# A change to a kernel

A Trainium2 kernel in raw Bass. Each change is traced through the code before it is run; then its result is given, and at the end why.

## The inputs

From the reference program:

~~~python
D_MODEL = 1024
BATCH = 1
SEQ = 4096
DEPTH = 1
DEC_BATCH = 8
DEC_SEQ = 4
PAST_LEN = 4096
PAGE_SIZE = 128
D_MIX = D_MODEL
POOL_W = D_MIX // 2
POOL_WINDOWS = (2, 4, 8, 16)
POOL_GROUPS = len(POOL_WINDOWS)
POOL_GC = POOL_W // POOL_GROUPS
POOL_HIST = max(POOL_WINDOWS) - 1
ATTN_W = D_MIX - POOL_W
HEAD_DIM = 64
N_HEADS = ATTN_W // HEAD_DIM
D_IN = 2 * POOL_W + 4 * ATTN_W + N_HEADS
Q_BLOCK = 128
EPS = 1e-6
ATTN_SCALE = 1.0 / math.sqrt(HEAD_DIM)
kernel_name = "hymba_pool_fox_decode_step"
_drawn_inputs = setup_inputs
def setup_inputs(seed: int = 0) -> dict:
    key = jax.random.key(seed)
    ks = jax.random.split(key, 16)
    n_pages = PAST_LEN // PAGE_SIZE
    n_used = DEC_BATCH * n_pages
    n_phys = (5 * n_used) // 4
    x_prompt = jax.random.normal(ks[0], (BATCH, SEQ, D_MODEL), jnp.float32)
    x_sample = jax.random.normal(ks[1], (DEC_BATCH, DEC_SEQ, D_MODEL), jnp.float32)
    cache_k = jax.random.normal(ks[2], (DEPTH, n_phys, PAGE_SIZE, N_HEADS, HEAD_DIM), jnp.float32)
    cache_v = jax.random.normal(ks[3], (DEPTH, n_phys, PAGE_SIZE, N_HEADS, HEAD_DIM), jnp.float32)
    cache_logf = jax.nn.log_sigmoid(1.0 + jax.random.normal(ks[4], (DEPTH, n_phys, PAGE_SIZE, N_HEADS), jnp.float32))
    state_pool = jax.random.normal(ks[5], (DEPTH, DEC_BATCH, POOL_HIST, POOL_W), jnp.float32)
    page_table = jax.random.permutation(ks[6], n_phys)[:n_used].reshape(DEC_BATCH, n_pages).astype(jnp.int32)
    norm_w = 1.0 + 0.05 * jax.random.normal(ks[7], (DEPTH, D_MODEL), jnp.float32)
    w_in = jax.random.normal(ks[8], (DEPTH, D_MODEL, D_IN), jnp.float32) * D_MODEL ** -0.5
    b_forget = 1.0 + 0.5 * jax.random.normal(ks[9], (DEPTH, N_HEADS), jnp.float32)
    pool_w = jax.random.normal(ks[10], (DEPTH, POOL_GROUPS, POOL_GC, POOL_GC), jnp.float32) * POOL_GC ** -0.5
    pool_scale = 1.0 + 0.1 * jax.random.normal(ks[11], (DEPTH, POOL_W), jnp.float32)
    w_out = jax.random.normal(ks[12], (DEPTH, D_MIX, D_MODEL), jnp.float32) * D_MIX ** -0.5
    norm_f = 1.0 + 0.05 * jax.random.normal(ks[13], (D_MODEL,), jnp.float32)
    return {"x_prompt": x_prompt, "x_sample": x_sample, "cache_k": cache_k, "cache_v": cache_v,
            "cache_logf": cache_logf, "state_pool": state_pool, "page_table": page_table,
            "norm_w": norm_w, "w_in": w_in, "b_forget": b_forget, "pool_w": pool_w,
            "pool_scale": pool_scale, "w_out": w_out, "norm_f": norm_f}
def setup_inputs(seed=0):
    import zlib
    import numpy as np
    out = dict(_drawn_inputs(seed))
    spreads = {}
    factors = {}
    for name, (base, spread) in spreads.items():
        noise = np.random.default_rng([zlib.crc32(name.encode()), seed]).standard_normal(out[name].shape)
        drawn = base * np.exp(spread * noise) if base else spread * noise
        out[name] = __import__('jax').numpy.asarray(drawn.astype(out[name].dtype))
    for name, factor in factors.items():
        out[name] = (out[name] * factor).astype(out[name].dtype)
    return out
~~~

## The kernel

This version passes the check below. Parts that the changes do not touch are left out, as marked.

~~~python
from contextlib import ExitStack
import concourse.bass as bass
from concourse import mybir
F32 = mybir.dt.float32
F32R = mybir.dt.float32r
BF16 = mybir.dt.bfloat16
I32 = mybir.dt.int32
U32 = mybir.dt.uint32
ALU = mybir.AluOpType
ACT = mybir.ActivationFunctionType
AX_X = mybir.AxisListType.X
P = 128
D = 1024
KC = D // P
W = 512
CH = W // P
H = 8
HD = 64
SEQ = 4096
TILE = 512
NT = SEQ // TILE
TT = TILE // P
NBLK = SEQ // P
DB, DS = 8, 4
NS = DB * DS
NPAGE = 32
PAGE = 128
# ... lines 28 to 42 left out
    def sb(self, name, shape, dt=F32):
        return self.ctx.enter_context(self.nc.sbuf_tensor(f"{self.prefix}_{name}", list(shape), dt))
    def ps(self, name, shape, dt=F32):
        return self.ctx.enter_context(self.nc.psum_tensor(f"{self.prefix}_{name}", list(shape), dt))
    def sem(self, name):
        self.sems.append(self.nc.alloc_semaphore(f"{self.prefix}_{name}"))
        return self.sems[-1]
class Chain:
    def __init__(self, eng, sem, base=0):
        self.eng, self.sem, self.base, self.n = eng, sem, base, 0
    def link(self, ins):
        self.n += 1
        ins.then_inc(self.sem, 1)
        self.eng.wait_ge(self.sem, self.base + self.n)
# ... lines 57 to 60 left out
def phase_project(nc, io, keep):
# ... lines 62 to 67 left out
    with ExitStack() as ctx:
# ... lines 69 to 73 left out
        h_t = m.sb("h_t", [P, KC, TILE])
# ... lines 75 to 102 left out
        lf_cols = m.sb("lf_cols", [P, NBLK, H])
# ... lines 104 to 108 left out
        const_loaded = m.sem("const_loaded")
# ... lines 110 to 139 left out
        f_turned_evac = m.sem("f_turned_evac")
# ... lines 141 to 152 left out
        ends_stored = m.sem("ends_stored")
# ... lines 154 to 160 left out
        def _(sp):
            def load_w(c):
                if c >= SLOTS:
                    sp.wait_ge(w_low_dve, c - SLOTS + 1)
                rows = w_in[c * P:(c + 1) * P]
# ... lines 166 to 174 left out
            sp.dma_start(b_col[:], io["b_forget"].rearrange("l h -> h l"), allow_slow_non_contiguous=True).then_inc(const_loaded, 16)
            sp.dma_start(b_row[:], io["b_forget"].to_broadcast([NS, H])).then_inc(const_loaded, 16)
            sp.wait_ge(s_evac, 3)
            sp.dma_start(io["q_s"], s_rows[:, 0]).then_inc(s_out, 16)
            sp.dma_start(io["k_sample"].rearrange("l b t h d -> (l b t) (h d)"), s_rows[:, 1]).then_inc(s_out, 16)
            sp.dma_start(io["v_sample"].rearrange("l b t h d -> (l b t) (h d)"), s_rows[:, 2]).then_inc(s_out, 16)
            sp.wait_ge(s_f, 4)
            sp.dma_start(io["logf_sample"].rearrange("l b t h -> (l b t) h"), fs[:, 3]).then_inc(s_out, 16)
            def super_tile(s, more):
# ... lines 184 to 188 left out
                sp.dma_start(io["h_t"][bass.ds(s, 1)].rearrange("a p k t -> p (a k) t"), h_t[:]).then_inc(h_t_stored, 16)
# ... lines 190 to 198 left out
                sp.dma_start(io["f_rows"][:, :, bass.ds(s * TILE, TILE)], f_parts[:].bitcast(F32)).then_inc(f_neg_stored, 16)
                for t in range(TT):
                    sp.wait_ge(v_evac, s * TT + (TT + t + 1))
                    sp.dma_start(v_out[bass.ds(s * TILE + t * P, P)], v_rows[:, t % 2]).then_inc(v_rows_stored[t % 2], 16)
                    for tk in K_TILES[t]:
                        sp.wait_ge(k_rows_evac, s * TT + (tk + 3))
# ... lines 205 to 214 stand in the diff
                sp.wait_ge(parts_stored[i], 16 * (2 * CH // PARTS * NT + 1))
            sp.wait_ge(f_neg_stored, 16 * (NT + 1))
# ... lines 217 to 220 left out
        def _(pool):
# ... lines 222 to 227 left out
            pool.sem_inc(f_turned_evac, 1)
# ... lines 229 to 238 left out
            nc.gpsimd.affine_select(out=keep["ident"][:], in_=keep["ident"][:], compare_op=ALU.not_equal,
                                    fill=1.0, base=0, pattern=[[-1, P]], channel_multiplier=1).then_inc(pool_const, 1)
            def rms_of(n, count, chain):
                pool.wait_ge(squares_ready, count)
                rows = NS if n == TT else P
                out = rms[0:rows, n:n + 1]
                chain.link(nc.gpsimd.tensor_tensor(out, squares[0:rows, n:n + 1], eps_sum[0:rows], ALU.add))
                nc.gpsimd.tensor_tensor(out, out, minus_half[0:rows], ALU.pow).then_inc(rms_ready, 1)
# ... lines 247 to 346 left out
            chain.link(nc.vector.tensor_reduce(f_sel[:], keep["ident"][:].rearrange("p (g r) -> p r g", g=4)[:, 32 - H:32], AX_X, ALU.add))
# ... lines 348 to 438 left out
        def _(pe):
            def turn(src, count, g, done):
                rows = src.shape[0]
# ... lines 442 to 445 left out
                    last = nc.tensor.transpose(tp[:, c, 0:rows], src[:, c], keep["ident"][0:rows, 0:rows])
# ... lines 447 to 452 left out
            for c in range(KC):
                pe.wait_ge(w_low_dve, c + 1)
                for n in range(3):
                    cols = slice(n * W, (n + 1) * W)
# ... lines 457 to 467 left out
            def super_tile(s, more):
                pe.wait_ge(h_split, s * SPLITS + TT)
                for u in range(2 * CH):
# ... lines 471 to 474 left out
                    cols = slice(u * P, (u + 1) * P)
# ... lines 476 to 481 left out
                    if u == 1:
                        pe.wait_ge(f_evac, s + 1)
                        pe.wait_ge(f_turned_evac, s + 1)
                        for c in range(KC):
                            rows = slice(c % 4 * 32, c % 4 * 32 + 32)
# ... lines 487 to 508 left out
                                last = nc.tensor.transpose(ft_ps[:, n], f_log[:, n * P:(n + 1) * P], keep["ident"][0:H, 0:H])
# ... lines 510 to 512 left out
                            last = nc.tensor.transpose(kt_ps[:, tk % 2, c * P:(c + 1) * P], k_stage[:, c, tk * P:(tk + 1) * P], keep["ident"][:])
# ... lines 514 to 518 left out
    def __init__(self, sem, per, credit=0):
        self.sem, self.per, self.credit = sem, per, credit
# ... lines 521 to 523 left out
def phase_attend(nc, io, keep):
    NB = H * NT
    KCHUNK = 1024
    NKC = SEQ // KCHUNK
    AHEAD = 7
    LATE = 2
    QUADS = 3
    STEPS = 2 * QUADS
    RING = 2 * STEPS
    SUMS = 6
    BIAS0 = HD + 1
# ... lines 535 to 543 stand in the diff
        return b // NT
    def row(b):
        return b % NT
    quad_base = [sum(row(a) + 1 for a in range(b)) for b in range(NB + 1)]
# ... lines 548 to 551 left out
    last_step = [2 * quad_base[b + 1] - 1 for b in range(NB)]
    unit_base = [TT * quad_base[b] for b in range(NB + 1)]
    NGROUP = NQUAD // QUADS
# ... lines 555 to 558 left out
    def starting(g):
        return [b for b in range(NB) if start_group[b] == g]
    def ending(g):
        return [b for b in range(NB) if end_group[b] == g]
    def most_units(g):
        return 4 * QUADS if g >= quad_base[NT] // QUADS and any(on_diagonal(QUADS * g + i) for i in range(QUADS)) else 4 * QUADS + 1
    units_by = [0] * NGROUP
    for g in reversed(range(NGROUP)):
        if starting(g + 1):
            units_by[g] = unit_base[starting(g + 1)[-1] + 1] + LATE
# ... lines 569 to 582 stand in the diff
        b = block_of[k // TT]
        u = k - unit_base[b]
        return b, u // (row(b) + 1), u % (row(b) + 1)
# ... lines 586 to 605 left out
    with ExitStack() as ctx:
        m = Alloc(nc, ctx, "at")
        k_all = [m.sb(f"k_all{i}", [P, SEQ], F32R) for i in range(2)]
        k_one = [m.sb(f"k_one{i}", [P, SEQ], F32R) for i in range(2)]
        v = m.sb("v", [P, 2, NBLK, HD])
        q_all = m.sb("q_all", [P, AHEAD, TILE], F32R)
        q_top = m.sb("q_top", [P, AHEAD, TILE], F32R)
        q_one = m.sb("q_one", [P, AHEAD, TILE], F32R)
# ... lines 614 to 623 left out
        base = m.sb("base", [P, H, NT])
# ... lines 625 to 628 left out
        st = m.ps("st", [P, 2, 2, TILE])
        o_ps = m.ps("o_ps", [P, 2, TILE])
# ... lines 631 to 636 stand in the diff
        v_loaded = [m.sem(f"v_loaded{i}") for i in range(2)]
        q_loaded = [m.sem(f"q_loaded{i}") for i in range(AHEAD)]
# ... lines 639 to 643 left out
        st_ready = m.sem("st_ready")
# ... lines 645 to 650 left out
        o_copied = m.sem("o_copied")
        o_stored = [m.sem(f"o_stored{i}") for i in range(2)]
# ... lines 653 to 658 stand in the diff
                rows, cols = slice(h % 2 * HD, (h % 2 + 1) * HD), slice(c * KCHUNK, (c + 1) * KCHUNK)
                high, low = (io["k_parts"][f, h // 2, rows, cols] for f in range(2))
# ... lines 661 to 677 stand in the diff
                sp.dma_start(k_one[h % 2][BIAS0:MINUS].bitcast(F32), io["f_rows"][h]).then_inc(bias_loaded[h % 2], 16)
            def load_v(h):
                if h >= 2:
                    sp.wait_ge(pv_done, last_step[(h - 1) * NT - 1] + 1)
                sp.dma_start(v[:, h % 2], v_rows[:, :, h]).then_inc(v_loaded[h % 2], 16)
            def store_o(b):
                h, j = head(b), row(b)
                sp.wait_ge(o_copied, b + 1)
                for half in range(2):
                    dst = io["attn_t"][half, h // 2, h % 2 * HD:(h % 2 + 1) * HD, j * TILE:(j + 1) * TILE]
                    sp.dma_start(dst, o_out[half * HD:(half + 1) * HD, b % 2]).then_inc(o_stored[b % 2], 16)
            def store_den(b):
                h, j = head(b), row(b)
# ... lines 691 to 706 stand in the diff
                load_k(1, c)
            q_next = AHEAD
            for g in range(NGROUP):
                for b in (ending(g - 1) if g >= 1 else []):
                    store_o(b)
# ... lines 712 to 718 stand in the diff
                if 1 <= head(b) < H - 1 and 0 <= part <= NKC:
                    if part == 0:
                        load_bias(head(b) + 1)
                        load_v(head(b) + 1)
# ... lines 723 to 732 left out
        def _(pool):
# ... lines 734 to 736 left out
            nc.gpsimd.affine_select(out=tri[:, TILE - P:TILE], in_=tri[:, TILE - P:TILE], compare_op=ALU.is_ge, fill=-BIG, base=0,
                                    pattern=[[-1, P]], channel_multiplier=1).then_inc(tri_ready, 1)
            nc.gpsimd.affine_select(out=keep_t[:], in_=keep_t[:], compare_op=ALU.is_ge, fill=0.0, base=0,
                                    pattern=[[1, P]], channel_multiplier=-1).then_inc(tri_ready, 1)
# ... lines 741 to 773 left out
        def _(act):
            def copy_shift(b, first):
                act.wait_ge(shift_spread, b + 1)
                act.wait_ge(q_loaded[b % AHEAD], (b // AHEAD + 1) * 80)
                nc.scalar.activation(q_one[HD:HD + 1, b % AHEAD], st[HD:HD + 1, 0, b - first], ACT.Copy).then_inc(shift_copied, 1)
            def copy_o(b):
                act.wait_ge(pv_done, last_step[b] + 1)
                if b >= 2:
                    act.wait_ge(o_stored[b % 2], b // 2 * 32)
                nc.scalar.activation(o_out[:, b % 2], o_ps[:, b % 2], ACT.Copy).then_inc(o_copied, 1)
            def exps(s):
# ... lines 785 to 788 left out
                act.wait_ge(st_ready, s + 1)
                if s >= RING:
                    act.wait_ge(pv_done, s - RING + 1)
                    act.wait_ge(summed, (s - RING) // 2 + 1)
                if c < j:
                    nc.scalar.activation(probs[:, s % RING], st[:, s % 2], ACT.Exp, bias=bias).then_inc(exp_done, 1)
                    return
                for half in range(2):
# ... lines 797 to 802 stand in the diff
            for g in range(NGROUP):
                for b in (ending(g - 1) if g >= 1 else []):
# ... lines 805 to 812 left out
        def _(dve):
            n_setup = [0]
            def link(ins):
# ... lines 816 to 828 stand in the diff
            link(nc.vector.tensor_tensor(f_pre[:], f_pre[:], keep["f_tot"][:], ALU.subtract))
            link(nc.vector.tensor_tensor(f_spread[:], f_pre[:].unsqueeze(1).to_broadcast([H, H, NT]),
                                         keep["ident"][0:H, 0:H].unsqueeze(2).to_broadcast([H, H, NT]), ALU.mult))
            link(nc.vector.tensor_copy(ident_r[:], keep["ident"][:]))
# ... lines 833 to 838 left out
            def unit(k):
# ... lines 840 to 843 left out
                if c == row(b):
                    nc.vector.tensor_tensor_reduce(out=mx[:, n % 2, 0:width], in0=mx[:, n % 2, 0:width], in1=tri[:, TILE - width:TILE], scale=1.0,
                                                   scalar=NO_MAX, op0=ALU.add, op1=ALU.max,
                                                   accum_out=max_parts[:, b % AHEAD, t, c:c + 1]).then_inc(bank_done, 1)
                    return
                nc.vector.tensor_reduce(max_parts[:, b % AHEAD, t, c:c + 1], mx[:, n % 2, 0:width], AX_X, ALU.max).then_inc(bank_done, 1)
# ... lines 850 to 859 left out
            def combine(b):
                h, j = head(b), row(b)
                dve.wait_ge(bank_done, bank_of["unit", unit_base[b + 1] - 1] + 1)
                if b >= 2:
                    dve.wait_ge(shift_spread, b - 1)
                nc.vector.tensor_reduce(shift_w[:, b % 2, :, HD], max_parts[:, b % AHEAD, :, 0:j + 1], AX_X, ALU.max, negate=True).then_inc(shift_ready, 1)
# ... lines 866 to 911 left out
        def _(pe):
# ... lines 913 to 938 left out
            def scores(s, half):
# ... lines 940 to 955 left out
                if half == 1:
                    last.then_inc(st_ready, 1)
# ... lines 958 to 975 left out
            def total(b):
# ... lines 977 to 983 left out
                for t in range(TT):
# ... lines 985 to 992 stand in the diff
                for k in units_after(g, 0):
                    unit(k)
                for place in range(2 * STEPS):
# ... lines 996 to 1012 left out
def phase_gates(nc, io, keep):
    NW = 3 * W
    DEN = H * SEQ // P
    HALO = 16
    WSLOTS = 4
    with ExitStack() as ctx:
# ... lines 1019 to 1021 left out
        h_t = m.sb("h_t", [P, KC, TILE])
# ... lines 1023 to 1031 left out
        early = m.sb("early", [P, CH, HALO])
# ... lines 1033 to 1055 left out
        const_loaded = m.sem("const_loaded")
# ... lines 1057 to 1064 left out
        setup = m.sem("setup")
# ... lines 1066 to 1086 left out
        def _(sp):
            sp.dma_start(norm_col[:], io["norm_w"].rearrange("l (c p) -> p (l c)", p=P), allow_slow_non_contiguous=True).then_inc(norm_loaded, 16)
            sp.dma_start(den, io["den"].rearrange("h (a t) -> (h a) t", t=DEN)).then_inc(den_loaded, 16)
            for c in range(KC):
                if c >= WSLOTS:
                    sp.wait_ge(w_low_dve, c - WSLOTS + 1)
                rows = w_in[c * P:(c + 1) * P]
# ... lines 1094 to 1125 left out
        def _(pool):
# ... lines 1127 to 1131 left out
            for g, w in enumerate(WINDOWS):
                old, new = band_hist[:, g].rearrange("p (b t) -> p b t", b=DB), band_new[:, g].rearrange("p (b t) -> p b t", b=DB)
                steps = [lambda: nc.gpsimd.memset(old, 1.0 / w), lambda: nc.gpsimd.memset(new, 1.0 / w)]
                steps += [lambda o=o, a=a, p=p, k=k: nc.gpsimd.affine_select(out=o, in_=o, compare_op=ALU.is_ge, fill=0.0,
                                                                           base=a, pattern=p, channel_multiplier=k)
# ... lines 1137 to 1182 left out
            def link(ins):
                n_setup[0] += 1
                ins.then_inc(setup, 1)
                dve.wait_ge(setup, n_setup[0])
# ... lines 1187 to 1213 left out
                    last = nc.vector.tensor_tensor(band_new[:, g], band_new[:, g], keep["ident"][0:NS, 0:NS], ALU.subtract)
# ... lines 1215 to 1340 left out
                last = nc.tensor.transpose(last_ps[:, g * P:(g + 1) * P], u_t[:, g, HALO + TILE - HIST:], keep["ident"][:])
            last.then_inc(last_turned, 1)
def phase_merge(nc, io, keep):
    UNIT = 2 * P
    A0, A1, GATE, POOL, INV = range(5)
    with ExitStack() as ctx:
# ... lines 1347 to 1366 left out
        const_loaded = m.sem("const_loaded")
# ... lines 1368 to 1371 left out
        setup = m.sem("setup")
# ... lines 1373 to 1468 left out
        def _(dve):
# ... lines 1470 to 1483 left out
            def split_mix(g, b, chain):
                dve.wait_ge(raw_loaded[b], g * 96 + 96)
                dve.wait_ge(acc_done.sem, acc_done.at(g, 2 * b + 2 - TT))
                r, high, low = raw[:, b], mix_high[:, b], mix_low[:, b]
# ... lines 1488 to 1530 left out
        def _(pe):
# ... lines 1532 to 1536 left out
            for c in range(KC):
                pe.wait_ge(w_split, c + 1)
                for half in range(2):
                    cols = slice(half * W, (half + 1) * W)
# ... lines 1541 to 1543 left out
            def super_tile(g, first=False):
                for t in range(TT):
# ... lines 1546 to 1551 left out
                    for half in range(2):
                        cols = slice(half * W, (half + 1) * W)
# ... lines 1554 to 1560 left out
def phase_decode(nc, io, keep):
    HB = DB // 2
    PG = 2
    STEP = PG * PAGE
    RING = 4
    STEPS = NPAGE // PG
    PAST = NPAGE * PAGE
    LOADED = HB // 2 * PG * 16
    R = HB * H * DS
    SETUP_ZERO = 3
    SETUP_TURNED = 6
    LF_TURN_AFTER = 3
    LF_SUM_AFTER = 7
    with ExitStack() as ctx:
# ... lines 1575 to 1578 left out
        lf_rows = m.sb("lf_rows", [P, NPAGE, R])
# ... lines 1580 to 1584 left out
        after = m.sb("after", [P, NPAGE])
# ... lines 1586 to 1598 left out
        qs = m.sb("qs", [NS, W])
        ks = m.sb("ks", [NS, W])
        vs = m.sb("vs", [NS, W])
        lfs = m.sb("lfs", [NS, H])
        q_blocks = m.sb("q_blocks", [P, DB, CH, H * DS])
        ks_t = m.sb("ks_t", [P, CH, NS])
        later = m.sb("later", [P, PAGE])
        mask_s = m.sb("mask_s", [NS, NS])
        upto_s = m.sb("upto_s", [NS, NS])
        sel = m.sb("sel", [NS, 2, R])
        sel_t = m.sb("sel_t", [P, 2, NS])
# ... lines 1610 to 1622 stand in the diff
        page_loaded_pool = [m.sem(f"page_loaded_pool{k}") for k in range(RING)]
        page_free = [m.sem(f"page_free{k}") for k in range(RING)]
        lf_gathered = m.sem("lf_gathered")
# ... lines 1626 to 1631 stand in the diff
        lf_ready = m.sem("lf_ready")
        lf_chain = m.sem("lf_chain")
        spread_ready = m.sem("spread_ready")
        after_done = m.sem("after_done")
        after_ready = m.sem("after_ready")
# ... lines 1637 to 1660 left out
        def load_step(eng, sequences, loaded, n):
            half, kind, st = n // (2 * STEPS), n // STEPS % 2, n % STEPS
            cache = (io["cache_k"], io["cache_v"])[kind]
            rows = cache[0].rearrange("n t h d -> t n (h d)")
            if n >= RING:
                eng.wait_ge(page_free[n % RING], n // RING)
            for b in sequences:
                for g in range(PG):
# ... lines 1669 to 1674 stand in the diff
        block = ctx.enter_context(nc.Block())
        @block.sync
# ... lines 1677 to 1704 stand in the diff
            chain.link(nc.gpsimd.affine_select(out=ms, in_=ms, compare_op=ALU.is_ge, fill=-BIG, base=0, pattern=[[-DS, DB], [-1, DS]], channel_multiplier=1))
            chain.link(nc.gpsimd.affine_select(out=ms, in_=ms, compare_op=ALU.is_ge, fill=-BIG, base=DS - 1, pattern=[[DS, DB], [0, DS]], channel_multiplier=-1))
            chain.link(nc.gpsimd.memset(us, -1.0))
            chain.link(nc.gpsimd.affine_select(out=us, in_=us, compare_op=ALU.is_ge, fill=0.0, base=0, pattern=[[DS, DB], [1, DS]], channel_multiplier=-1))
            nc.gpsimd.affine_select(out=us, in_=us, compare_op=ALU.is_ge, fill=0.0, base=0, pattern=[[-DS, DB], [0, DS]], channel_multiplier=1).then_inc(new_masks_built, 1)
            for n in range(RING, 4 * STEPS):
# ... lines 1711 to 1716 stand in the diff
                    if g >= 2:
                        act.wait_ge(sc_done, g - 1)
# ... lines 1719 to 1724 stand in the diff
                    g = half * STEPS + st
                    if g >= RING:
                        act.wait_ge(pt_done, g - RING + 1)
                    nc.scalar.activation(probs[:, g % RING], s[:, st * STEP:(st + 1) * STEP], ACT.Exp, bias=shift[:],
                                         accum_out=sums[:, st:st + 1]).then_inc(exp_done, 1)
        @block.vector
# ... lines 1731 to 1736 stand in the diff
                last = nc.vector.tensor_copy(sel[:, half].rearrange("p (b h q) -> p b h q", b=HB, h=H),
                                             tokens.unsqueeze(2).to_broadcast([NS, HB, H, DS]))
            start.link(last)
            start.link(nc.vector.tensor_copy(head_sel[:].rearrange("p (b h q) -> p b h q", b=HB, h=H),
                                             ident[0:H, 0:H].unsqueeze(1).unsqueeze(3).to_broadcast([H, HB, H, DS])))
            assert start.n == SETUP_ZERO
# ... lines 1743 to 1752 stand in the diff
                if half:
                    dve.wait_ge(after_done, half)
                nc.vector.tensor_reduce(lf_total[:], lf_pages[:, half].rearrange("p (t h) -> p h t", h=H), AX_X, ALU.add).then_inc(lf_chain, 1)
                dve.wait_ge(lf_chain, n + 1)
                nc.vector.tensor_tensor(lf_spread[:].rearrange("p (b h q) -> p b h q", b=HB, h=H),
                                        lf_total[:].unsqueeze(1).unsqueeze(3).to_broadcast([P, HB, H, DS]),
                                        in_block[:].unsqueeze(2).unsqueeze(3).to_broadcast([P, HB, H, DS]), ALU.mult).then_inc(spread_ready, 1)
            def copy_after(half):
                dve.wait_ge(after_done, half + 1)
                nc.vector.tensor_copy(after[:], after_ps).then_inc(after_ready, 1)
            dve.wait_ge(later_built, 1)
            dve.wait_ge(lf_chain, 1)
            nc.vector.tensor_tensor(later_parts[:], later[:].rearrange("p (b g) -> p b g", b=HB),
                                    in_block[:].unsqueeze(2).to_broadcast([P, HB, NPAGE]), ALU.mult).then_inc(lf_chain, 1)
            dve.wait_ge(lf_chain, 2)
            nc.vector.tensor_reduce(later_page[:], later_parts[:].rearrange("p b g -> p g b"), AX_X, ALU.add).then_inc(lf_chain, 1)
            dve.wait_ge(const_loaded, 64)
# ... lines 1770 to 1776 left out
            nc.vector.tensor_copy(lfs_rows[:].rearrange("p (b h q) -> p b h q", b=HB, h=H),
                                  lfs[:].unsqueeze(1).unsqueeze(3).to_broadcast([NS, HB, H, DS]))
            nc.vector.tensor_copy(ks_t[:], qk_ps[:, CH * NS:].rearrange("p (c t) -> p c t", c=CH))
# ... lines 1780 to 1790 stand in the diff
                        dve.wait_ge(sc_done, g - 1)
                    for b in range(HB):
                        dve.wait_ge(kt_done, g * 8 + 2 * b + 2)
                        nc.vector.tensor_copy(k_t[:, g % 2, b, 2:4].rearrange("p c t -> p (c t)"), kt[:, (2 * b + 1) % 4]).then_inc(kt_evac_dve, 1)
                    nc.vector.nop().then_inc(page_free[k_step(half, st) % RING], 1)
                def evac_scores(st):
                    g = half * STEPS + st
                    dve.wait_ge(sc_done, g + 1)
                    cols = s[:, st * STEP:(st + 1) * STEP]
                    for i in range(PG):
                        page = st * PG + i
                        last = nc.vector.tensor_scalar(s[:, page * PAGE:(page + 1) * PAGE], sc[:, g % 2, i * PAGE:(i + 1) * PAGE], after[:, page:page + 1], None, ALU.add)
                        last.then_inc(sc_evac, 1)
# ... lines 1804 to 1811 stand in the diff
                nc.vector.tensor_copy(s[:, PAST:], new_ps).then_inc(new_evac, 1)
                nc.vector.tensor_reduce(max_parts[:, STEPS:], new_ps, AX_X, ALU.max).then_inc(max_chain, 1)
# ... lines 1814 to 1818 left out
                for st in range(STEPS):
                    g = half * STEPS + st
                    dve.wait_ge(pt_done, g + 1)
                    if st >= 2:
                        n = v_step(half, st - 2)
                        dve.wait_ge(page_free[n % RING], n // RING + 1)
                    nc.vector.tensor_copy(probs_t[:, g % 2].rearrange("p i r -> p (i r)"), kt[:, g % 2, 0:PG * R]).then_inc(pt_copied, 1)
# ... lines 1826 to 1831 left out
                dve.wait_ge(page_free[n % RING], n // RING + 1)
# ... lines 1833 to 1843 left out
        def _(pe):
            ident = keep["ident"]
            def turn_lf(half):
                pe.wait_ge(lf_gathered, 32)
                if half:
# ... lines 1849 to 1856 stand in the diff
                pe.wait_ge(spread_ready, half + 1)
                if half:
                    pe.wait_ge(after_ready, half)
                nc.tensor.matmul(after_ps, lf_spread[:], later_page[:], start=True, stop=True).then_inc(after_done, 1)
            def turn(half, st):
# ... lines 1862 to 1864 left out
                for b in range(HB):
                    for pair, evac in enumerate((kt_evac_act, kt_evac_dve)):
                        if g * HB + b >= 2:
                            pe.wait_ge(evac, g * HB + b - 1)
                        bank = kt[:, (2 * b + pair) % 4].rearrange("p (c t) -> p c t", c=2)
# ... lines 1870 to 1895 left out
            def weigh(half, st):
# ... lines 1897 to 1904 left out
                last.then_inc(page_free[n % RING], 1)
            pe.wait_ge(const_loaded, 64)
            pe.wait_ge(setup, SETUP_ZERO)
            for n, rows in enumerate((qs, ks)):
                for c in range(CH):
                    nc.tensor.transpose(qk_ps[:, (n * CH + c) * NS:(n * CH + c + 1) * NS], rows[:, c * P:(c + 1) * P], ident[0:NS, 0:NS])
# ... lines 1911 to 1924 stand in the diff
                if half:
# ... lines 1926 to 1934 left out
                nc.tensor.transpose(pn_ps, probs_new[:], ident[:]).then_inc(new_turned, 1)
# ... lines 1936 to 1955 left out
            "ident": m.sb("ident", [P, P]),
# ... lines 1957 to 1969 left out
_OUTS = [("y_prompt", (1, SEQ, D)), ("y_sample", (DB, DS, D)),
         ("k_prompt", (1, 1, SEQ, H, HD)), ("v_prompt", (1, 1, SEQ, H, HD)),
# ... lines 1972 to 1978 stand in the diff
    import numpy as _np
# ... lines 1980 to 1983 left out
    arrays, io = {}, {}
# ... lines 1985 to 1987 left out
        io[name] = nc.dram_tensor(f"in_{name}_dram", a.shape, _mybir.dt.from_np(a.dtype), kind="ExternalInput").ap()
    for name, shape in _OUTS:
        io[name] = nc.dram_tensor(f"out_{name}_dram", shape, F32, kind="ExternalOutput").ap()
    for name, shape in _SCRATCH:
        io[name] = nc.dram_tensor(f"scratch_{name}", shape, F32, kind="Internal").ap()
# ... lines 1993 to 1995 left out
~~~

## The check

Each version is built for the chip and then run in the instruction-level simulator with its race detector on. The run must end, and the outputs must be finite and agree with the reference within bounds. A version can fail by a data race, a semaphore race, a deadlock, NaN or inf, wrong values, a read of memory that it has not written, or a refusal by the build. The simulator fills memory that was never written with NaN and refuses most reads of bytes that still belong to an earlier tile. The race detector takes semaphore waits and drains, with what follows from them, as order. Queue order serves between TensorE's matmuls and transposes, except in the row-tile case below; on another engine it does not order a compute instruction's write after an earlier compute instruction's read, whatever the distance. It also counts as data races, when nothing orders them, two engines on one PSUM bank and 32-partition quadrant, reads included; two matmuls from different row tiles of one tiling mode into one bank and quadrant; and two Pool instructions in which different Q7 cores both read or both write the same 16 partitions, the cores being counted from each operand's start partition. A wait on an engine's compute instruction covers its earlier compute instructions. Most reads of SBUF or PSUM bytes last written under another tensor's name are refused, padding included.

## Change 1, to the kernel above

~~~diff
--- before.py
+++ after.py
@@ -205,10 +205,14 @@
                         sp.dma_start(k_out[bass.ds(s * TILE + tk * P, P)], k_rows[:, tk % 2]).then_inc(k_rows_stored[tk % 2], 16)
             with sp.Fori(0, NT - 1) as s:
                 super_tile(s, True)
+            logf_out = io["logf_prompt"].rearrange("l b (g p) h -> p (l b g) h", p=P)
+            early = (NT - 1) * TT
+            sp.wait_ge(f_turned_evac, NT)
+            sp.dma_start(logf_out[:, 0:early], lf_cols[:, 0:early]).then_inc(ends_stored, 16)
             super_tile(NT - 1, False)
             sp.wait_ge(f_turned_evac, NT + 1)
-            sp.dma_start(io["logf_prompt"].rearrange("l b (g p) h -> p (l b g) h", p=P), lf_cols[:]).then_inc(ends_stored, 16)
-            sp.wait_ge(ends_stored, 16)
+            sp.dma_start(logf_out[:, early:NBLK], lf_cols[:, early:NBLK]).then_inc(ends_stored, 16)
+            sp.wait_ge(ends_stored, 32)
             sp.wait_ge(s_out, 64)
             sp.wait_ge(h_t_stored, 16 * NT)
             for i in range(PARTS):
@@ -535,9 +539,8 @@
     KR = HD + 3
     MINUS = HD + 5
     KM = HD + 7
-    ROWS_READY = 7
-    SPREAD_READY = 12
-    MASKS_READY = 15
+    SPREAD_READY = 5
+    MASKS_READY = 8
     NO_MAX = -3.0e38
     KEEP = 3.0e38
     def head(b):
@@ -569,14 +572,14 @@
         if g + 1 < NGROUP:
             units_by[g] = max(units_by[g], units_by[g + 1] - most_units(g + 1))
         units_by[g] = min(units_by[g], unit_base[NB])
-    EARLY = units_by[0] - most_units(0)
+    EARLY = unit_base[starting(0)[-1] + 1] + LATE
     assert EARLY >= unit_base[starting(0)[-1] + 1]
     def units_in(g):
         return range(units_by[g - 1] if g else EARLY, units_by[g])
     def units_after(g, place):
         units = units_in(g)
         if len(units) > 2 * STEPS:
-            return units[place:place + 1]
+            return units[place * len(units) // (2 * STEPS + 1):(place + 1) * len(units) // (2 * STEPS + 1)]
         places = [1 + i * 2 * STEPS // len(units) for i in range(len(units))]
         return [k for k, p in zip(units, places) if p == place]
     def unit_at(k):
@@ -631,6 +634,8 @@
         mx = m.ps("mx", [P, 2, TILE])
         setup = m.sem("setup")
         setup_pe = m.sem("setup_pe")
+        rows_first = m.sem("rows_first")
+        rows_later = m.sem("rows_later")
         tri_ready = m.sem("tri_ready")
         k_loaded = [[m.sem(f"k_loaded{i}_{c}") for c in range(NKC)] for i in range(2)]
         bias_loaded = [m.sem(f"bias_loaded{i}") for i in range(2)]
@@ -653,6 +658,17 @@
         den_stored = [m.sem(f"den_stored{i}") for i in range(2)]
         v_rows = io["v_prompt"].rearrange("l b (g p) h d -> p (l b g) h d", p=P)
         block = ctx.enter_context(nc.Block())
+        def load_q(eng, b):
+            h, j, n = head(b), row(b), b % AHEAD
+            if b >= AHEAD:
+                eng.wait_ge(st_ready, last_step[b - AHEAD] + 1)
+            rows, cols = slice(h % 2 * HD, (h % 2 + 1) * HD), slice(j * TILE, (j + 1) * TILE)
+            high, low = (io["q_parts"][f, h // 2, rows, cols] for f in range(2))
+            eng.dma_start(q_top[0:HD, n].bitcast(F32), high).then_inc(q_loaded[n], 16)
+            eng.dma_start(q_top[MINUS:KM, n].bitcast(F32), io["f_rows"][h, 2:4, cols]).then_inc(q_loaded[n], 16)
+            eng.dma_start(q_all[0:HD, n].bitcast(F32), high).then_inc(q_loaded[n], 16)
+            eng.dma_start(q_all[HD:P, n].bitcast(F32), high).then_inc(q_loaded[n], 16)
+            eng.dma_start(q_one[0:HD, n].bitcast(F32), low).then_inc(q_loaded[n], 16)
         @block.sync
         def _(sp):
             def load_k(h, c):
@@ -661,17 +677,6 @@
                 sp.dma_start(k_one[h % 2][0:HD, cols].bitcast(F32), high).then_inc(k_loaded[h % 2][c], 16)
                 sp.dma_start(k_all[h % 2][0:HD, cols].bitcast(F32), high).then_inc(k_loaded[h % 2][c], 16)
                 sp.dma_start(k_all[h % 2][HD:P, cols].bitcast(F32), low).then_inc(k_loaded[h % 2][c], 16)
-            def load_q(b):
-                h, j, n = head(b), row(b), b % AHEAD
-                if b >= AHEAD:
-                    sp.wait_ge(st_ready, last_step[b - AHEAD] + 1)
-                rows, cols = slice(h % 2 * HD, (h % 2 + 1) * HD), slice(j * TILE, (j + 1) * TILE)
-                high, low = (io["q_parts"][f, h // 2, rows, cols] for f in range(2))
-                sp.dma_start(q_top[0:HD, n].bitcast(F32), high).then_inc(q_loaded[n], 16)
-                sp.dma_start(q_top[MINUS:KM, n].bitcast(F32), io["f_rows"][h, 2:4, cols]).then_inc(q_loaded[n], 16)
-                sp.dma_start(q_all[0:HD, n].bitcast(F32), high).then_inc(q_loaded[n], 16)
-                sp.dma_start(q_all[HD:P, n].bitcast(F32), high).then_inc(q_loaded[n], 16)
-                sp.dma_start(q_one[0:HD, n].bitcast(F32), low).then_inc(q_loaded[n], 16)
             def load_bias(h):
                 if h >= 2:
                     sp.wait_ge(st_ready, last_step[(h - 1) * NT - 1] + 1)
@@ -691,16 +696,17 @@
                 sp.wait_ge(bank_done, bank_of["den", b] + 1)
                 dst = io["den"][h, j * TILE:(j + 1) * TILE].rearrange("(t p) -> t p", t=TT)
                 sp.dma_start(dst, den_out[0:P:32, b % 2]).then_inc(den_stored[b % 2], 16)
-            sp.wait_ge(setup, ROWS_READY)
+            load_k(0, 0)
             load_bias(0)
-            load_q(0)
-            for c in range(NKC):
+            load_q(sp, 0)
+            load_k(0, 1)
+            load_q(sp, 2)
+            load_v(0)
+            for c in range(2, NKC):
                 load_k(0, c)
-                load_q(c + 1)
-                if c == 0:
-                    load_v(0)
+                load_q(sp, c + 1)
             for b in range(NKC + 1, AHEAD):
-                load_q(b)
+                load_q(sp, b)
             load_bias(1)
             load_v(1)
             for c in range(NKC):
@@ -712,7 +718,7 @@
                 for b in (ending(g - 2) if g >= 2 else []):
                     store_den(b)
                 while q_next < NB and end_group[q_next - AHEAD] <= g - 1:
-                    load_q(q_next)
+                    load_q(sp, q_next)
                     q_next += 1
                 b = block_of[QUADS * g]
                 part = g - start_group[head(b) * NT + 3]
@@ -797,6 +803,17 @@
                     at = (2 * (s % 2) + half) * P
                     last = nc.scalar.activation(probs[:, s % RING, half, at:TILE], st[:, s % 2, half, at:TILE], ACT.Exp, bias=bias)
                 last.then_inc(exp_done, 1)
+            const = io["const_rows"]
+            slots = AHEAD * TILE
+            top_flat, one_flat = (t[:].rearrange("p n t -> p (n t)").bitcast(F32) for t in (q_top, q_one))
+            act.dma_start(k_one[0][HD:HD + 1].bitcast(F32), const[0:1]).then_inc(rows_first, 16)
+            act.dma_start(k_one[0][MINUS:KM].bitcast(F32), const[1:2].to_broadcast([KM - MINUS, SEQ])).then_inc(rows_first, 16)
+            act.dma_start(top_flat[HD:HD + 1], const[2:3, 0:slots]).then_inc(rows_first, 16)
+            act.dma_start(top_flat[BIAS0:MINUS], const[0:1, 0:slots].to_broadcast([MINUS - BIAS0, slots])).then_inc(rows_first, 16)
+            load_q(act, 1)
+            act.dma_start(one_flat[BIAS0:KR], const[0:1, 0:slots].to_broadcast([KR - BIAS0, slots])).then_inc(rows_later, 16)
+            act.dma_start(k_one[1][HD:HD + 1].bitcast(F32), const[0:1]).then_inc(rows_later, 16)
+            act.dma_start(k_one[1][MINUS:KM].bitcast(F32), const[1:2].to_broadcast([KM - MINUS, SEQ])).then_inc(rows_later, 16)
             act.wait_ge(setup, MASKS_READY)
             for b in starting(0):
                 copy_shift(b, 0)
@@ -816,13 +833,6 @@
                 n_setup[0] += 1
                 ins.then_inc(setup, 1)
                 dve.wait_ge(setup, n_setup[0])
-            for t in k_one:
-                link(nc.vector.memset(t[HD:P].bitcast(F32), -1.0))
-                link(nc.vector.memset(t[HD:HD + 1].bitcast(F32), 1.0))
-            link(nc.vector.memset(q_top[HD:P].bitcast(F32), 1.0))
-            link(nc.vector.memset(q_top[HD:HD + 1].bitcast(F32), 0.0))
-            link(nc.vector.memset(q_one[HD:P].bitcast(F32), 1.0))
-            assert n_setup[0] == ROWS_READY
             link(nc.vector.memset(shift_w[:].bitcast(F32), 0.0))
             link(nc.vector.memset(f_one[:], 1.0))
             link(nc.vector.tensor_tensor_scan(f_pre[:], f_one[:], keep["f_tot"][:], 0.0, ALU.mult, ALU.add))
@@ -985,8 +995,10 @@
                     last = nc.tensor.matmul(mx[t * 32:(t + 1) * 32, n % 2, 0:P], keep["ones"][:, 0:32], quad_sum[:, sum_slot(q), t * P:(t + 1) * P],
                                             start=True, stop=True)
                 last.then_inc(bank_ready, 1)
+            pe.wait_ge(rows_first, 64)
             for k in range(EARLY):
                 unit(k)
+            pe.wait_ge(rows_later, 48)
             for b in starting(0):
                 spread_shift(b, 0)
             for g in range(NGROUP):
@@ -1610,13 +1622,14 @@
         head_sel = m.sb("head_sel", [H, R])
         head_mask = m.sb("head_mask", [P, H])
         lfs_rows = m.sb("lfs_rows", [NS, R])
+        const = m.sb("const", [SEQ // P, 3, P])
         kt = m.ps("kt", [P, 4, 512])
         sc = m.ps("sc", [P, 2, 512])
         o = m.ps("o", [P, W])
         misc = m.ps("misc", [P, 512])
         after_ps, new_ps, pn_ps = misc[:, 0:NPAGE], misc[:, 32:64], misc[0:NS, 64:192]
         hm_ps, sel_ps = misc[:, 192:200], misc[:, 200:264]
-        qk_ps = sc[:, 0, 0:2 * CH * NS]
+        qk_ps = o[:, 0:2 * CH * NS]
         const_loaded = m.sem("const_loaded")
         table_loaded = m.sem("table_loaded")
         page_loaded_sp = [m.sem(f"page_loaded_sp{k}") for k in range(RING)]
@@ -1626,6 +1639,9 @@
         masks = m.sem("masks")
         later_built = m.sem("later_built")
         new_masks_built = m.sem("new_masks_built")
+        rows_built = m.sem("rows_built")
+        rows_stored = m.sem("rows_stored")
+        lf_ready_act = m.sem("lf_ready_act")
         setup = m.sem("setup")
         turned = m.sem("turned")
         lf_turned = m.sem("lf_turned")
@@ -1669,6 +1685,11 @@
                     at = (half * HB + b) * NPAGE + st * PG + g
                     page = eng.value_load(table[0:1, at:at + 1], min_val=0, max_val=cache.shape[1] - 1)
                     eng.dma_start(pages[:, n % RING, b, g], rows[:, bass.ds(page, 1)].rearrange("t n c -> t (n c)")).then_inc(loaded[n % RING], 16)
+        def lf_in(banks, b):
+            lf = banks.rearrange("p a (h b g) -> p (a h) b g", h=CH, b=HB)
+            return lf[:, :, b].rearrange("p h g -> p g h").unsqueeze(3).to_broadcast([P, NPAGE, H, DS])
+        def lf_out(b):
+            return lf_rows[:].rearrange("p g (b h q) -> p b g h q", b=HB, h=H)[:, b]
         def wait_pages(eng, n):
             for loaded in (page_loaded_sp, page_loaded_pool):
                 eng.wait_ge(loaded[n % RING], (n // RING + 1) * LOADED)
@@ -1677,28 +1698,24 @@
         def _(sp):
             sp.dma_start(table[:], io["page_table"].rearrange("(a b) p -> a (b p)", a=1)).then_inc(table_loaded, 16)
             sp.dma_start(page_of[:], io["page_table"].rearrange("(f b) p -> (b p) f", f=2), allow_slow_non_contiguous=True).then_inc(table_loaded, 16)
-            sp.dma_start(qs[:], io["q_s"]).then_inc(const_loaded, 16)
-            sp.dma_start(ks[:], io["k_sample"].rearrange("l b t h d -> (l b t) (h d)")).then_inc(const_loaded, 16)
-            sp.dma_start(vs[:], io["v_sample"].rearrange("l b t h d -> (l b t) (h d)")).then_inc(const_loaded, 16)
-            sp.dma_start(lfs[:], io["logf_sample"].rearrange("l b t h -> (l b t) h")).then_inc(const_loaded, 16)
             sp.wait_ge(table_loaded, 32)
             for n in range(4 * STEPS):
                 load_step(sp, range(0, HB // 2), page_loaded_sp, n)
             sp.wait_ge(out_copied, 1)
             sp.dma_start(io["attn_s"], out_s[:]).then_inc(out_stored, 16)
             sp.wait_ge(out_stored, 16)
+            sp.wait_ge(rows_stored, 16)
         @block.gpsimd
         def _(pool):
+            chain = Chain(pool, masks)
+            chain.link(nc.gpsimd.memset(later[:], 1.0))
+            nc.gpsimd.affine_select(out=later[:], in_=later[:], compare_op=ALU.is_ge, fill=0.0, base=-1, pattern=[[-1, PAGE]], channel_multiplier=1).then_inc(later_built, 1)
             pool.wait_ge(table_loaded, 32)
+            load_step(pool, range(HB // 2, HB), page_loaded_pool, 0)
             for half in range(2):
                 nc.gpsimd.indirect_dma_start(lf_pages[:, half], None, io["cache_logf"][0].rearrange("n t h -> n (t h)"),
                                              bass.IndirectOffsetOnAxis(page_of[:, half:half + 1], 0)).then_inc(lf_gathered, 16)
-            for n in range(2):
-                load_step(pool, range(HB // 2, HB), page_loaded_pool, n)
-            chain = Chain(pool, masks)
-            chain.link(nc.gpsimd.memset(later[:], 1.0))
-            nc.gpsimd.affine_select(out=later[:], in_=later[:], compare_op=ALU.is_ge, fill=0.0, base=-1, pattern=[[-1, PAGE]], channel_multiplier=1).then_inc(later_built, 1)
-            for n in range(2, RING):
+            for n in range(1, RING):
                 load_step(pool, range(HB // 2, HB), page_loaded_pool, n)
             ms, us = mask_s[:].rearrange("p (b t) -> p b t", b=DB), upto_s[:].rearrange("p (b t) -> p b t", b=DB)
             chain.link(nc.gpsimd.memset(ms, 0.0))
@@ -1711,6 +1728,12 @@
                 load_step(pool, range(HB // 2, HB), page_loaded_pool, n)
         @block.scalar
         def _(act):
+            act.dma_start(qs[:], io["q_s"]).then_inc(const_loaded, 16)
+            act.dma_start(ks[:], io["k_sample"].rearrange("l b t h d -> (l b t) (h d)")).then_inc(const_loaded, 16)
+            act.dma_start(lfs[:], io["logf_sample"].rearrange("l b t h -> (l b t) h")).then_inc(const_loaded, 16)
+            act.dma_start(vs[:], io["v_sample"].rearrange("l b t h d -> (l b t) (h d)")).then_inc(const_loaded, 16)
+            act.wait_ge(rows_built, 1)
+            act.dma_start(io["const_rows"].rearrange("r (p c) -> p r c", p=SEQ // P), const[:]).then_inc(rows_stored, 16)
             for half in range(2):
                 for st in range(STEPS):
                     g = half * STEPS + st
@@ -1719,6 +1742,11 @@
                     for b in range(HB):
                         act.wait_ge(kt_done, g * 8 + 2 * b + 1)
                         nc.scalar.activation(k_t[:, g % 2, b, 0:2].rearrange("p c t -> p (c t)"), kt[:, 2 * b % 4], ACT.Copy).then_inc(kt_evac_act, 1)
+                    if g == 0:
+                        act.wait_ge(lf_turned, 1)
+                        for b in range(HB // 2, HB):
+                            last = nc.scalar.activation(lf_out(b), lf_in(sc[:], b), ACT.Copy)
+                        last.then_inc(lf_ready_act, 1)
                 act.wait_ge(shift_ready, half + 1)
                 nc.scalar.activation(probs_new[:], s[:, PAST:], ACT.Exp, bias=shift[:], accum_out=sums[:, STEPS:STEPS + 1]).then_inc(exp_new, 1)
                 for st in range(STEPS):
@@ -1731,6 +1759,9 @@
         def _(dve):
             start = Chain(dve, setup)
             ident = keep["ident"]
+            for r, value in enumerate((1.0, -1.0, 0.0)):
+                last = nc.vector.memset(const[:, r], value)
+            last.then_inc(rows_built, 1)
             start.link(nc.vector.memset(q_blocks[:], 0.0))
             for half in range(2):
                 tokens = ident[0:NS, half * HB * DS:(half + 1) * HB * DS].rearrange("p (b q) -> p b q", b=HB)
@@ -1743,10 +1774,8 @@
             nc.vector.tensor_reduce(in_block[:], ident[:].rearrange("p (b g) -> p b g", b=HB), AX_X, ALU.add).then_inc(lf_chain, 1)
             def lf_copy(half):
                 dve.wait_ge(lf_turned, half + 1)
-                lf = kt[:, 2:4].rearrange("p a (h b g) -> p (a h) b g", h=CH, b=HB)
-                for b in range(HB):
-                    rows = lf_rows[:].rearrange("p g (b h q) -> p b g h q", b=HB, h=H)[:, b]
-                    last = nc.vector.tensor_copy(rows, lf[:, :, b].rearrange("p h g -> p g h").unsqueeze(3).to_broadcast([P, NPAGE, H, DS]))
+                for b in range(HB if half else HB // 2):
+                    last = nc.vector.tensor_copy(lf_out(b), lf_in(kt[:, 2:4] if half else sc[:], b))
                 last.then_inc(lf_ready, 1)
             def lf_sums(half, n):
                 dve.wait_ge(lf_gathered, 32)
@@ -1780,11 +1809,9 @@
             start.link(nc.vector.tensor_copy(head_mask[:], hm_ps))
             start.link(nc.vector.tensor_copy(sel_t[:], sel_ps.rearrange("p (f t) -> p f t", f=2)))
             assert start.n == SETUP_TURNED
-            lf_sums(0, 3)
-            lf_copy(0)
-            copy_after(0)
             for half in range(2):
-                dve.wait_ge(after_ready, half + 1)
+                if half:
+                    dve.wait_ge(after_ready, half + 1)
                 def evac_kt(st):
                     g = half * STEPS + st
                     if g >= 2:
@@ -1804,8 +1831,14 @@
                     dve.wait_ge(sc_evac, (g + 1) * PG)
                     nc.vector.tensor_reduce(max_parts[:, st:st + 1], cols, AX_X, ALU.max).then_inc(max_chain, 1)
                 evac_kt(0)
+                if half == 0:
+                    lf_sums(0, 3)
+                    lf_copy(0)
                 for st in range(1, STEPS):
                     evac_kt(st)
+                    if half == 0 and st == 1:
+                        copy_after(0)
+                        dve.wait_ge(after_ready, 1)
                     evac_scores(st - 1)
                 evac_scores(STEPS - 1)
                 dve.wait_ge(new_done, half + 1)
@@ -1849,8 +1882,9 @@
                     pe.wait_ge(kt_evac_act, half * STEPS * HB)
                     pe.wait_ge(kt_evac_dve, half * STEPS * HB)
                 by_head = lf_pages[:, half].rearrange("p (t h) -> p t h", h=H)
+                banks = kt[:, 2:4] if half else sc[:]
                 for h in range(H):
-                    last = nc.tensor.transpose(kt[:, 2 + h // 4, h % 4 * P:(h % 4 + 1) * P], by_head[:, :, h], ident[:])
+                    last = nc.tensor.transpose(banks[:, h // 4, h % 4 * P:(h % 4 + 1) * P], by_head[:, :, h], ident[:])
                 last.then_inc(lf_turned, 1)
             def sum_after(half):
                 pe.wait_ge(lf_chain, 3)
@@ -1911,14 +1945,19 @@
             for half in range(2):
                 nc.tensor.transpose(sel_ps[:, half * NS:(half + 1) * NS], sel[:, half], ident[0:NS, 0:NS])
             nc.tensor.matmul(hm_ps, head_sel[:], ident[0:H, 0:H], start=True, stop=True).then_inc(turned, 1)
-            turn_lf(0)
-            sum_after(0)
-            pe.wait_ge(setup, SETUP_TURNED)
             for half in range(2):
-                pe.wait_ge(lf_ready, half + 1)
+                if half:
+                    pe.wait_ge(lf_ready, half + 1)
                 turn(half, 0)
+                if half == 0:
+                    turn_lf(0)
                 for st in range(1, STEPS):
                     turn(half, st)
+                    if half == 0 and st == 1:
+                        sum_after(0)
+                        pe.wait_ge(setup, SETUP_TURNED)
+                        pe.wait_ge(lf_ready, 1)
+                        pe.wait_ge(lf_ready_act, 1)
                     score(half, st - 1)
                 score(half, STEPS - 1)
                 pe.wait_ge(new_masks_built, 1)
@@ -1972,7 +2011,7 @@
          ("logf_prompt", (1, 1, SEQ, H)), ("pool_prompt", (1, 1, HIST, W)),
          ("k_sample", (1, DB, DS, H, HD)), ("v_sample", (1, DB, DS, H, HD)),
          ("logf_sample", (1, DB, DS, H)), ("pool_sample", (1, DB, HIST, W))]
-_SCRATCH = [("h_t", (NT, P, KC, TILE)), ("q_parts", (2, CH, P, SEQ)), ("k_parts", (2, CH, P, SEQ)), ("f_rows", (H, 4, SEQ)),
+_SCRATCH = [("h_t", (NT, P, KC, TILE)), ("q_parts", (2, CH, P, SEQ)), ("k_parts", (2, CH, P, SEQ)), ("f_rows", (H, 4, SEQ)), ("const_rows", (3, SEQ)),
             ("q_s", (NS, W)), ("attn_t", (2, CH, P, SEQ)), ("den", (H, SEQ)), ("inv_den", (H, SEQ)), ("attn_s", (NS, W)), ("pool_t", (CH, P, SEQ)),
             ("gate_t", (CH, P, SEQ)), ("pool_s", (NS, W)), ("gate_s", (NS, W))]
 def kernel(**inputs):
~~~

### Trace

1. Hunks in order.
 - Project: the `logf_prompt` store is split at column `early`. It touches `lf_cols`, `f_turned_evac`, `ends_stored`.
 - Attend constants: `SPREAD_READY` becomes 5, `MASKS_READY` 8; `ROWS_READY` goes.
 - `EARLY` and the dense branch of `units_after` change the schedule of max units.
 - New semaphores `rows_first`, `rows_later`; `load_q` takes an engine.
 - SP load order changes and the `setup` wait goes.
 - ACT loads constant rows into `k_one`, `q_top`, `q_one` from `const_rows`. Seven DVE memsets go. PE gains two waits.
 - Decode: tile `const`; `qk_ps` moves from `sc` to `o`; new semaphores `rows_built`, `rows_stored`, `lf_ready_act`; helpers `lf_in`, `lf_out`.
 - Decode queues: small loads move to ACT, Pool order changes, and ACT copies part of `lf_rows`. DVE and PE move the half-0 log-forget work into the key loop, and half 0 is turned into `sc`.
 - Scratch: `const_rows` (3, 4096).

2. Project store. `early` = 7*4 = 28. `f_turned_evac` begins at 1 by `pool.sem_inc`, and the final wait is `NT + 1` = 9, so one increment per super tile. Value 8 means tiles 0 to 6, which are columns 0 to 27. The last tile owns columns 28 to 31, disjoint from the DMA in flight. The only printed wait on `ends_stored` is for 32, the full count of two DMAs. This part is sound.

3. Attend counts. The removed loop makes 2*2 links, plus 2 and 1, so 7. 12-7 = 5 and 15-7 = 8, as written.

4. Do the DMAs cover the removed memsets? HD = 64, BIAS0 = 65, KR = 67, MINUS = 69, KM = 71. `k_one`: row 64 gets 1.0, rows 65-68 come from `load_bias`, rows 69-70 get -1.0. `q_top`: row 64 gets 0, rows 65-68 get 1.0, rows 69-70 come from `load_q`. `q_one`: rows 65-66 get 1.0 and row 64 comes from `copy_shift`. `slots` = 7*512 = 3584, within 4096. Rows from KM upward (KR for `q_one`) are no longer written; the matmul slices are left out, and the names KR and KM fit those bounds. None of these writes overlap each other. `rows_first` collects 4*16 = 64 and `rows_later` 3*16 = 48, matching the two PE waits.

5. Are all q slots loaded? SP does 0, 2, then 3, 4, then 5, 6; ACT does 1. K chunks 0, 1, 2, 3 are all loaded. Slot 1 is next loaded for block 8 by SP, after `st_ready` passes `last_step[1]`. The scores of block 1 follow `copy_shift(1)`, which waits for `q_loaded[1]` at 80, so the two increment sets stay apart.

6. Units. `quad_base` starts 0, 1, 3, 6, 10, so `starting(0)` = [0, 1], `unit_base[2]` = 12 and `EARLY` = 14. Working backwards through `units_by` puts `units_by[0]` at about 42, so group 0 holds about 28 units. The new slice splits len over 13 places with the floor formula, and consecutive bounds meet, so nothing is skipped or repeated. With exactly 13 units it gives one each, as before. Unit 23, the last of block 2, lands about place 4. The DVE's group loop and the bank ordering are left out; the printed PE caller loops over the returned list. Unit 41 is in block 4, whose q and K chunk are among the initial loads.

7. Who writes `const_rows`? DVE's three memsets precede `rows_built`, ACT waits 1, stores, and SP waits `rows_stored` 16 before decode ends. The order of the phases is left out, so whether decode precedes attend is not visible here.

8. `qk_ps` in `o`: 2*4*32 = 256 columns, inside one bank. DVE finishes reading before the probabilities it later copies, and those precede `weigh`, so the accumulation by `weigh` in `o` comes after.

9. Small loads: four DMAs on `const_loaded` still total 64, and the printed waits ask 64. On Pool, `later` is linked between memset and select. The page loads keep ring order 0, then 1 to 3, and `lf_gathered` is waited at 32.

10. Could the moved half-0 work deadlock? PE runs `turn(0, 0)`, `turn_lf(0)`, `turn(0, 1)`, `sum_after(0)`, then waits. DVE runs `evac_kt(0)`, `lf_sums`, `lf_copy(0)`, `evac_kt(1)`, `copy_after(0)`. `lf_copy(0)` needs `lf_turned` 1, already issued by PE without DVE's second step; `copy_after(0)` needs `after_done`, issued after `turn(0, 1)`, whose banks `evac_kt(1)` frees. ACT's copy needs only `lf_turned`. No cycle. The `misc` write of `sum_after(0)` waits `spread_ready`, which DVE raises after its linked reads of `hm_ps` and `sel_ps`.

11. Who reads `sc` after `turn_lf(0)`? It fills `banks[:, h // 4, ...]` with `banks = sc[:]`, so both banks on all 128 partitions. DVE: `dve.wait_ge(self...)` does not appear; the line is `dve.wait_ge(lf_turned, half + 1)`, then `tensor_copy(lf_out(b), lf_in(...sc[:], b))` for b = 0, 1. ACT: `act.wait_ge(lf_turned, 1)`, then `activation(lf_out(b), lf_in(sc[:], b), ACT.Copy)` for b = 2, 3.

12. Do the sequences lie in different banks? `lf_in` rearranges "p a (h b g)" with a = 2 banks, h = 4, b = 4, g = 32. Sequence b takes columns h*128 + b*32 .. +31 of both banks. So b = 0, 1 on DVE and b = 2, 3 on ACT use disjoint columns, yet each instruction spans bank 0 and bank 1 of `sc` in all four quadrants.

13. Does anything order the two? ACT before its copies has waited only on `kt_done`, `lf_turned` and its own preliminaries. DVE before `lf_copy(0)` has waited on `kt_done`, `lf_gathered`, `lf_chain` and `lf_turned`. ACT's `lf_ready_act` is waited by PE alone; DVE's `lf_ready` likewise in the printed lines. Neither follows the other. The Trainium skill's PSUM page says a ScalarE read with a VectorE read on one bank and quadrant collides even at disjoint columns, and the race check counts reads too. By contrast the `kt` evacuation gives ACT banks 0 and 2 and DVE banks 1 and 3. The `lf_rows` outputs themselves are disjoint.

14. The later overwrite of `sc` by `score(0, 0)` waits both ready semaphores, so it is covered; the reader pair is not.

15. Weighing. The unordered ACT and DVE reads of `sc` follow from the printed waits on every schedule, because the missing order does not depend on timing. The unseen phase order and operand slices are only possibilities. The forecast is a data race reported as a PSUM bank conflict in decode, half 0.

Verdict before the run: it fails with a data race (chance of passing: 6 in 100).

### Result

The version failed with a data race.

~~~text
PsumBankConflict: PSUM bank conflict (core 0): DVE READ(dc_sc) and the earlier Activation READ(dc_sc) both use PSUM bank 4, partitions 0-31, and nothing orders them: the earlier instruction is Activation instruction #217 and engine DVE is only synchronized with Activation instructions through #213.
Prior Instruction I-9195 : ACT Activation out=[dt.float32@dc_lf_rows_set+96:[[4096, 128], [128, 32], [1, 32]]] in=[dt.float32@dc_sc_set+96:[[1024, 128], [1, 32], [128, 8], [0, 4]], 0, 1, 0] func=ActivationFunctionType.Copy  update:S[dc_lf_ready_act]++1
Current Instruction I-9587 : DVE TensorCopy wait:S[dc_lf_turned]>=1 out=[dt.float32@dc_lf_rows_set:[[4096, 128], [128, 32], [1, 32]]] in=[dt.float32@dc_sc_set:[[1024, 128], [1, 32], [128, 8], [0, 4]]] 
~~~

## Trying a fix

Steps 12 and 13 found it. PSUM bank 4 is bank 0 of `sc`: instruction #217 is ACT's copy at offset 96, b = 3, and the DVE copy at offset 0 is b = 0. Both span eight heads, hence both banks. A repair that keeps both engines copying can divide the work by bank, heads 0-3 and 4-7.

~~~diff
--- before.py
+++ after.py
@@ -1686,9 +1686,9 @@
                     page = eng.value_load(table[0:1, at:at + 1], min_val=0, max_val=cache.shape[1] - 1)
                     eng.dma_start(pages[:, n % RING, b, g], rows[:, bass.ds(page, 1)].rearrange("t n c -> t (n c)")).then_inc(loaded[n % RING], 16)
-        def lf_in(banks, b):
+        def lf_in(banks, b, heads):
             lf = banks.rearrange("p a (h b g) -> p (a h) b g", h=CH, b=HB)
-            return lf[:, :, b].rearrange("p h g -> p g h").unsqueeze(3).to_broadcast([P, NPAGE, H, DS])
-        def lf_out(b):
-            return lf_rows[:].rearrange("p g (b h q) -> p b g h q", b=HB, h=H)[:, b]
+            return lf[:, heads, b].rearrange("p h g -> p g h").unsqueeze(3).to_broadcast([P, NPAGE, heads.stop - heads.start, DS])
+        def lf_out(b, heads):
+            return lf_rows[:].rearrange("p g (b h q) -> p b g h q", b=HB, h=H)[:, b, :, heads]
         def wait_pages(eng, n):
             for loaded in (page_loaded_sp, page_loaded_pool):
@@ -1745,6 +1745,7 @@
                     if g == 0:
                         act.wait_ge(lf_turned, 1)
-                        for b in range(HB // 2, HB):
-                            last = nc.scalar.activation(lf_out(b), lf_in(sc[:], b), ACT.Copy)
+                        heads = slice(CH, H)
+                        for b in range(HB):
+                            last = nc.scalar.activation(lf_out(b, heads), lf_in(sc[:], b, heads), ACT.Copy)
                         last.then_inc(lf_ready_act, 1)
                 act.wait_ge(shift_ready, half + 1)
@@ -1775,6 +1776,7 @@
             def lf_copy(half):
                 dve.wait_ge(lf_turned, half + 1)
-                for b in range(HB if half else HB // 2):
-                    last = nc.vector.tensor_copy(lf_out(b), lf_in(kt[:, 2:4] if half else sc[:], b))
+                heads = slice(0, H if half else CH)
+                for b in range(HB):
+                    last = nc.vector.tensor_copy(lf_out(b, heads), lf_in(kt[:, 2:4] if half else sc[:], b, heads))
                 last.then_inc(lf_ready, 1)
             def lf_sums(half, n):
~~~

In half 0 DVE now reads only bank 0 of `sc` and ACT only bank 1, for all four sequences. Their `lf_rows` outputs split by head and together cover every element, and `score(0, 0)` still waits for both ready semaphores, whose counts are unchanged. The access patterns keep four dimensions. The remaining risk is a second fault that the conflict hid, chiefly in attend's unit schedule and constant rows, parts of which are left out. Chance of passing: 77 in 100.

The patched version passed the check.

The pass confirms that dividing the `sc` copies by bank ends the conflict and that the check finds no second fault; the patched version was not run on a chip. It cures the fault: both engines still copy, with no added wait. Each copies half the heads for four sequences, so half 0 takes eight instructions instead of four. The forecast's "reads only bank 0 of `sc`" holds for these copies alone: `evac_scores` reads `sc[:, g % 2]`.

## Why change 1 failed

The rule that decides the case is that ScalarE and VectorE must be ordered on one PSUM bank and quadrant, reads included, even at disjoint columns. The check states it, and so does the Trainium skill's PSUM page. Before the change DVE alone copied, from `kt[:, 2:4]`, so those transposes had no second reader.

A chip would be exposed to harm: that page measured `PSUM_COLLISION` and wrong read data for overlapping ScalarE and VectorE reads. This kernel's overlap on a chip is not run.

The trace in hindsight. Steps 11 to 13 decided it, with the right engines, columns and missing order. Step 4 on unwritten rows from KM upward, step 6 on the DVE group loop, and step 7 on phase order rested on left-out lines. The patched version leaves those parts alone, so its pass settles these doubts for the simulator, along with the deadlock question of step 10.

To carry over. When two engines access PSUM with no order between them, work out which banks and quadrants each engine's access pattern spans. Disjoint columns of one bank and quadrant still conflict, even when both engines only read.
